# Attention phase: score-weighting queue carried across heads, deferred head output, later loads of V and the gate, log-sum scratch moved to PSUM

A Trainium2 kernel in Tile, reviewed for correctness before it was run.

## The reference

~~~python
import math
import jax, jax.numpy as jnp
from jax import lax
import numpy as np
D_MODEL = 1024
BATCH = 1
SEQ = 1024
DEPTH = 2
DEC_BATCH = 8
DEC_SEQ = 1
PAST_LEN = 1024
PAGE_SIZE = 128
N_A_LAYERS = DEPTH // 2
N_B_LAYERS = DEPTH - N_A_LAYERS
HEAD_DIM = 64
N_HEADS = D_MODEL // HEAD_DIM
ATTN_DIM = N_HEADS * HEAD_DIM
CONV_DIM = D_MODEL
CONV_WIDTH = 31
Q_BLOCK = 128
EPS = 1e-6
kernel_name = "yoco_conformer_conv_fox_decoder_step"
def rmsnorm(x, g):
    xf = x.astype(jnp.float32)
    y = xf * lax.rsqrt(jnp.mean(xf * xf, axis=-1, keepdims=True) + EPS)
    return (y * g.astype(jnp.float32)).astype(x.dtype)
def layernorm(x, g, b):
    xf = x.astype(jnp.float32)
    xc = xf - jnp.mean(xf, axis=-1, keepdims=True)
    y = xc * lax.rsqrt(jnp.mean(xc * xc, axis=-1, keepdims=True) + EPS)
    return (y * g.astype(jnp.float32) + b.astype(jnp.float32)).astype(x.dtype)
def depthwise_causal(u_full, w, b):
    y = lax.conv_general_dilated(
        u_full, w[:, None, :].astype(u_full.dtype), window_strides=(1,), padding='VALID',
        dimension_numbers=('NWC', 'WIO', 'NWC'), feature_group_count=u_full.shape[-1])
    return y + b.astype(y.dtype)
def conv_mixer(x, buf, norm_g, w_in, conv_w, conv_b, ln_g, ln_b, w_out):
    u = rmsnorm(x, norm_g) @ w_in
    a, g, z = jnp.split(u, 3, axis=-1)
    glu = a * jax.nn.sigmoid(g)
    full = jnp.concatenate([buf.astype(glu.dtype), glu], axis=1)
    y = jax.nn.silu(layernorm(depthwise_causal(full, conv_w, conv_b), ln_g, ln_b))
    out = (y * jax.nn.silu(z)) @ w_out
    new_buf = full[:, full.shape[1] - (CONV_WIDTH - 1):]
    return x + out, new_buf
def shared_kv(x, kv_norm, kv_w, kv_fb, k_norm):
    b, t, _ = x.shape
    u = rmsnorm(x, kv_norm) @ kv_w
    k = rmsnorm(u[..., :ATTN_DIM].reshape(b, t, N_HEADS, HEAD_DIM), k_norm)
    v = u[..., ATTN_DIM:2 * ATTN_DIM].reshape(b, t, N_HEADS, HEAD_DIM)
    logf = jax.nn.log_sigmoid((u[..., 2 * ATTN_DIM:] + kv_fb).astype(jnp.float32))
    return k, v, logf
def fox_attend(q, k, v, cq, ck, q_pos, k_pos):
    b, tq, h, d = q.shape
    blk = min(Q_BLOCK, tq)
    nb = tq // blk
    kf = k.astype(jnp.float32)
    vf = v.astype(jnp.float32)
    ckh = jnp.swapaxes(ck, 1, 2)
    qb = jnp.swapaxes(q.reshape(b, nb, blk, h, d), 0, 1)
    cqb = jnp.swapaxes(cq.reshape(b, nb, blk, h), 0, 1)
    pb = q_pos.reshape(nb, blk)
    scale = 1.0 / math.sqrt(d)
    def block(args):
        qi, ci, pi = args
        s = jnp.einsum('bqhd,bkhd->bhqk', qi.astype(jnp.float32), kf) * scale
        s = s + jnp.swapaxes(ci, 1, 2)[..., :, None] - ckh[..., None, :]
        s = jnp.where((k_pos[None, :] <= pi[:, None])[None, None], s, -jnp.inf)
        p = jax.nn.softmax(s, axis=-1)
        return jnp.einsum('bhqk,bkhd->bqhd', p, vf)
    o = lax.map(block, (qb, cqb, pb))
    return jnp.swapaxes(o, 0, 1).reshape(b, tq, h, d).astype(v.dtype)
def fox_mixer(x, k, v, cq, ck, q_pos, k_pos, norm_g, w_in, q_g, w_out):
    b, t, _ = x.shape
    u = rmsnorm(x, norm_g) @ w_in
    q = rmsnorm(u[..., :ATTN_DIM].reshape(b, t, N_HEADS, HEAD_DIM), q_g)
    z = u[..., ATTN_DIM:]
    o = fox_attend(q, k, v, cq, ck, q_pos, k_pos).reshape(b, t, ATTN_DIM)
    return x + (o * jax.nn.silu(z)) @ w_out
def setup_inputs(seed: int = 0) -> dict:
    key = jax.random.key(seed)
    ks = jax.random.split(key, 24)
    n_pages = PAST_LEN // PAGE_SIZE
    n_used = DEC_BATCH * n_pages
    n_pool = n_used + max(1, n_used // 4)
    nrm = jax.random.normal
    f32 = jnp.float32
    page_table = jax.random.permutation(ks[0], n_pool)[:n_used].reshape(DEC_BATCH, n_pages).astype(jnp.int32)
    return {
        'x_prompt': nrm(ks[1], (BATCH, SEQ, D_MODEL), f32),
        'x_sample': nrm(ks[2], (DEC_BATCH, DEC_SEQ, D_MODEL), f32),
        'state_conv': nrm(ks[3], (N_A_LAYERS, DEC_BATCH, CONV_WIDTH - 1, CONV_DIM), f32),
        'cache_k': nrm(ks[4], (n_pool, PAGE_SIZE, N_HEADS, HEAD_DIM), f32),
        'cache_v': nrm(ks[5], (n_pool, PAGE_SIZE, N_HEADS, HEAD_DIM), f32),
        'cache_logf': jax.nn.log_sigmoid(2.0 + 0.5 * nrm(ks[6], (n_pool, PAGE_SIZE, N_HEADS), f32)),
        'page_table': page_table,
        'a_norm': 1.0 + 0.02 * nrm(ks[7], (N_A_LAYERS, D_MODEL), f32),
        'a_w_in': nrm(ks[8], (N_A_LAYERS, D_MODEL, 3 * CONV_DIM), f32) * D_MODEL ** -0.5,
        'a_conv_w': nrm(ks[9], (N_A_LAYERS, CONV_WIDTH, CONV_DIM), f32) * CONV_WIDTH ** -0.5,
        'a_conv_b': 0.02 * nrm(ks[10], (N_A_LAYERS, CONV_DIM), f32),
        'a_ln_g': 1.0 + 0.02 * nrm(ks[11], (N_A_LAYERS, CONV_DIM), f32),
        'a_ln_b': 0.02 * nrm(ks[12], (N_A_LAYERS, CONV_DIM), f32),
        'a_w_out': nrm(ks[13], (N_A_LAYERS, CONV_DIM, D_MODEL), f32) * CONV_DIM ** -0.5,
        'kv_norm': 1.0 + 0.02 * nrm(ks[14], (D_MODEL,), f32),
        'kv_w': nrm(ks[15], (D_MODEL, 2 * ATTN_DIM + N_HEADS), f32) * D_MODEL ** -0.5,
        'kv_fb': 2.0 + 0.5 * nrm(ks[16], (N_HEADS,), f32),
        'k_norm': 1.0 + 0.02 * nrm(ks[17], (HEAD_DIM,), f32),
        'b_norm': 1.0 + 0.02 * nrm(ks[18], (N_B_LAYERS, D_MODEL), f32),
        'b_w_in': nrm(ks[19], (N_B_LAYERS, D_MODEL, 2 * ATTN_DIM), f32) * D_MODEL ** -0.5,
        'q_norm': 1.0 + 0.02 * nrm(ks[20], (N_B_LAYERS, HEAD_DIM), f32),
        'b_w_out': nrm(ks[21], (N_B_LAYERS, ATTN_DIM, D_MODEL), f32) * ATTN_DIM ** -0.5,
    }
def reference(x_prompt, x_sample, state_conv, cache_k, cache_v, cache_logf, page_table,
              a_norm, a_w_in, a_conv_w, a_conv_b, a_ln_g, a_ln_b, a_w_out,
              kv_norm, kv_w, kv_fb, k_norm, b_norm, b_w_in, q_norm, b_w_out):
    xp, xs = x_prompt, x_sample
    bp, tp, _ = xp.shape
    bs, ts, _ = xs.shape
    conv_p, conv_s = [], []
    for layer in range(DEPTH):
        if layer < N_A_LAYERS:
            i = layer
            buf0 = jnp.zeros((bp, CONV_WIDTH - 1, CONV_DIM), xp.dtype)
            xp, nbp = conv_mixer(xp, buf0, a_norm[i], a_w_in[i], a_conv_w[i], a_conv_b[i],
                                 a_ln_g[i], a_ln_b[i], a_w_out[i])
            xs, nbs = conv_mixer(xs, state_conv[i], a_norm[i], a_w_in[i], a_conv_w[i], a_conv_b[i],
                                 a_ln_g[i], a_ln_b[i], a_w_out[i])
            conv_p.append(nbp)
            conv_s.append(nbs)
            if layer == N_A_LAYERS - 1:
                k_p, v_p, logf_p = shared_kv(xp, kv_norm, kv_w, kv_fb, k_norm)
                k_s, v_s, logf_s = shared_kv(xs, kv_norm, kv_w, kv_fb, k_norm)
                c_p = jnp.cumsum(logf_p, axis=1)
                pos_p = jnp.arange(tp)
                past_k = cache_k[page_table].reshape(bs, -1, N_HEADS, HEAD_DIM)
                past_v = cache_v[page_table].reshape(bs, -1, N_HEADS, HEAD_DIM)
                past_f = cache_logf[page_table].reshape(bs, -1, N_HEADS)
                past_len = past_k.shape[1]
                k_all = jnp.concatenate([past_k.astype(k_s.dtype), k_s], axis=1)
                v_all = jnp.concatenate([past_v.astype(v_s.dtype), v_s], axis=1)
                c_all = jnp.cumsum(jnp.concatenate([past_f.astype(jnp.float32), logf_s], axis=1), axis=1)
                c_s = c_all[:, past_len:]
                qpos_s = past_len + jnp.arange(ts)
                kpos_s = jnp.arange(past_len + ts)
        else:
            j = layer - N_A_LAYERS
            xp = fox_mixer(xp, k_p, v_p, c_p, c_p, pos_p, pos_p,
                           b_norm[j], b_w_in[j], q_norm[j], b_w_out[j])
            xs = fox_mixer(xs, k_all, v_all, c_s, c_all, qpos_s, kpos_s,
                           b_norm[j], b_w_in[j], q_norm[j], b_w_out[j])
    conv_prompt = jnp.stack(conv_p, axis=0)
    conv_sample = jnp.stack(conv_s, axis=0)
    return (xp, xs, conv_prompt, conv_sample, k_p, v_p, logf_p, k_s, v_s, logf_s)
_drawn_inputs = setup_inputs
def setup_inputs(seed=0):
    import zlib
    import numpy as np
    out = dict(_drawn_inputs(seed))
    spreads = {}
    factors = {'cache_logf': 3.045,
     'a_norm': 2.683,
     'a_conv_b': 4.118,
     'a_ln_g': 6.66,
     'a_ln_b': 7.886,
     'kv_norm': 2.858,
     'k_norm': 2.854,
     'b_norm': 8.0,
     'q_norm': 8.0}
    for name, (base, spread) in spreads.items():
        noise = np.random.default_rng([zlib.crc32(name.encode()), seed]).standard_normal(out[name].shape)
        drawn = base * np.exp(spread * noise) if base else spread * noise
        out[name] = __import__('jax').numpy.asarray(drawn.astype(out[name].dtype))
    for name, factor in factors.items():
        out[name] = (out[name] * factor).astype(out[name].dtype)
    return out
~~~

## The kernel before

This version passed the check below.

Parts that the change does not touch are left out, as marked.

~~~python
import math
from contextlib import ExitStack
import concourse.bass as bass
import concourse.tile as tile
from concourse import bass_utils, mybir
from concourse.masks import make_identity
from concourse._compat import with_exitstack
F32 = mybir.dt.float32
F32R = mybir.dt.float32r
BF16 = mybir.dt.bfloat16
I32 = mybir.dt.int32
AF = mybir.ActivationFunctionType
ALU = mybir.AluOpType
AX = mybir.AxisListType
PSUM = bass.MemoryType.PSUM
DRAM = bass.MemoryType.DRAM
P = 128
D = 1024
T = 1024
NS = 8
TA = T + NS
KT = D // P
NH = 16
HD = 64
CW = 31
NPG = 8
EPS = 1e-6
CH = [(0, 264), (264, 384), (648, 384)]
CEARLY = 2
FW = 30 + TA
# ... lines 31 to 37 left out
NPOOL = (NP0, NP1, NP2, NP3, NP4, NP4, NP6, NP7)
CSPLIT = 4
NF = 28
APACE0 = (1, 4, 4)
APACE = (4, 5, 4)
ZPACE = 3
SPAST = 0
NX0 = 1
PSB = 4
PSC = 2
LCH = [(0, 128), (128, 128), (256, 256), (512, 256), (768, 256), (1024, 8)]
EARLY = {(13, 0): "a0", (15, 0): "b0"}
ORDER = "g0 a1 a2 o0 b1 a3 b2 o1 a4 b3 o2 a5 b4 o3 b5 o4 o5"
XNP = (2,)
XPC = 4
XPA = 4
CV0 = 512
XB = 8
XA = 4
WB = 5
NLAG = 1
AVB = 2
KINDS = (0, 0, 1, 1, 2, 2, 3, 3)
QNB = 5
# ... lines 62 to 67 left out
APUMP = (AP0, AP1, AP2, AP3, AP4, AP5)
ZPUMP = 5
VDVE = 4
TLAG = 3
SPOS = 2
KHB = 6
TNB = 3
QORD = (0, 4, 1, 5, 2, 6, 3, 7)
PS_S = 2
PS_O = 1
PTB = 3
PHB = 4
VHB = 2
LAGW = 3
PLO = ((0, 0), (0, 2), (1, 0), (1, 6))
OBANK = 0
DEXP = 1
DLO = 1
EXB = 2
TBB = 1
OGV = (0, 1)
PLO2 = ((0, 2), (1, 0), (1, 4))
VHI = 0
VLO = 0
QS = 0
VB = 6
VD = 3
TS = 5
KHD = 6
NRT = 4
ST = 3
FT = 4
VE = 2
LEAD = 16
W0E = 2
THR = 2
CHQ = 1
QW = 2
TPOS = 0
QT = 1
QK = 0
QV = 0
QZ = 0
SMF = (128, 256, 384, 512)
SMS = (384,)
PS_Q = 3
MAN = ""
WPRI = 1
WOPRI = 1
START = "w0 n0 t0 w1 n1 n2"
X0V = 1
DLS = 0
DLT = 6
PAT = "FSFSFSFFSFSFFS"
# ... lines 122 to 126 left out
def tile_step(ctx, tc, xt, st, stT, vecs, cwT, win, wout, wqkv, wf, wbo, hvec, qgf, ck, cv, cf, pt,
              y_p, y_s, conv_p, conv_s, k_p, v_p, lf_p, k_s, v_s, lf_s):
    nc = tc.nc
    V, S, G, PE, SY = nc.vector, nc.scalar, nc.gpsimd, nc.tensor, nc.sync
    cst = ctx.enter_context(tc.tile_pool(name="cst", bufs=1))
    drm = ctx.enter_context(tc.tile_pool(name="drm", bufs=1, space=DRAM))
    vec = cst.tile([P, KT, 6], F32, name="vec")
    SY.dma_start(out=vec, in_=vecs.rearrange("p (k v) -> p k v", k=KT))
    ident = cst.tile([P, P], F32, name="ident")
    make_identity(nc, ident)
    ones = cst.tile([P, P], F32, name="ones")
    V.memset(ones, 1.0)
    eps_t = cst.tile([P, 1], F32, name="eps_t")
# ... lines 140 to 142 left out
    x1_scr = drm.tile([TA, D], F32, name="x1_scr")
    z_scr = drm.tile([KT, P, T], F32, name="z_scr")
    vt_scr = drm.tile([NH, T, P], F32, name="vt_scr")
    qt_scr = drm.tile([2, D, T], F32, name="qt_scr")
    kt_scr = drm.tile([2, D, T], F32, name="kt_scr")
    c_scr = drm.tile([NH, 10, T], F32, name="c_scr")
    qs_scr = drm.tile([NS, D], F32, name="qs_scr")
    hv = cst.tile([P, 2 * HD], F32, name="hv")
    SY.dma_start(out=hv, in_=hvec)
    qg = cst.tile([P, 3], F32, name="qg")
# ... lines 153 to 155 left out
    upper = cst.tile([P, P], F32, name="upper")
    G.affine_select(out=upper, in_=ones, pattern=[[1, P]], compare_op=ALU.is_ge, fill=0.0, base=0, channel_multiplier=-1)
    after = cst.tile([P, P], F32, name="after")
    V.tensor_tensor(out=after, in0=ones, in1=upper, op=ALU.subtract)
    onec = cst.tile([P, 2 * NS - 1], F32, name="onec")
    V.memset(onec, 0.0)
    V.memset(onec[:, NS - 1:NS], 1.0)
    identr = cst.tile([P, P], F32R, name="identr")
    V.tensor_copy(out=identr, in_=ident)
    maskt = cst.tile([P, P], BF16, name="maskt")
    V.memset(maskt, 0.0)
    G.affine_select(out=maskt, in_=maskt, pattern=[[1, P]], compare_op=ALU.is_ge, fill=-1e30, base=0, channel_multiplier=-1)
    identb = cst.tile([P, P], BF16, name="identb")
    make_identity(nc, identb)
    maskb = cst.tile([P, P], BF16, name="maskb")
    V.memset(maskb, 0.0)
    G.affine_select(out=maskb, in_=maskb, pattern=[[-1, P]], compare_op=ALU.is_ge, fill=-1e30, base=0, channel_multiplier=1)
    xs = cst.tile([P, KT, 40], F32R, name="xs")
# ... lines 174 to 188 left out
    def rsqrt_small(sp, v, n, pn, out):
        i = sp.tile([P, n], F32, tag="rq", name="rq_i")
        V.tensor_scalar(out=i[:pn].bitcast(I32), in0=v.bitcast(I32), scalar1=1, scalar2=None, op0=ALU.logical_shift_right)
        y = sp.tile([P, n], F32, tag="rq", name="rq_y")
        V.tensor_scalar(out=y[:pn].bitcast(I32), in0=i[:pn].bitcast(I32), scalar1=-1.0, scalar2=float(0x5F3759DF), op0=ALU.mult, op1=ALU.add)
        for it in range(3):
            a = sp.tile([P, n], F32, tag="rq", name="rq_a")
            V.scalar_tensor_tensor(out=a[:pn], in0=y[:pn], scalar=-0.5, in1=y[:pn], op0=ALU.mult, op1=ALU.mult)
            V.tensor_tensor(out=a[:pn], in0=a[:pn], in1=v, op=ALU.mult)
            y2 = out if it == 2 else sp.tile([P, n], F32, tag="rq", name="rq_y")[:pn]
            V.scalar_tensor_tensor(out=y2, in0=a[:pn], scalar=1.5, in1=y[:pn], op0=ALU.add, op1=ALU.mult)
            y = y2
    pN = ctx.enter_context(tc.tile_pool(name="N", bufs=2))
    class Act:
        def __init__(self, name):
            self.h, self.l = [pN.tile([P, KT, TA], F32R, tag="act", name=name + x) for x in "hl"]
        def hi(self, k, o, n):
            return self.h[:, k, o:o + n]
        def lo(self, k, o, n):
            return self.l[:, k, o:o + n]
    def proj(ps, w, act, o, n):
# ... lines 210 to 215 left out
    with ExitStack() as pa:
        pF = pa.enter_context(tc.tile_pool(name="F", bufs=NF))
        sm = pa.enter_context(tc.tile_pool(name="smA", bufs=4))
        pk = pa.enter_context(ExitStack())
        psB = pk.enter_context(tc.tile_pool(name="psB", bufs=PSB, space=PSUM))
        psC = pk.enter_context(tc.tile_pool(name="psC", bufs=PSC, space=PSUM))
        wk = pk.enter_context(tc.tile_pool(name="wkA", bufs=3))
        xb = [XA]
        def half(name):
            return wk.tile([P, 512], F32, tag="x", name=name, bufs=xb[0])
        def ft(name, dt=F32):
            return pF.tile([P, FW], dt, tag="F", name=name)
        def bank(name):
            return psB.tile([P, 512], F32, tag="b", name=name)
# ... lines 230 to 251 left out
        def xnorm(ci):
            for _, tn, x in xts[ci]:
                sq, v, y = half("sq").bitcast(BF16), sm.tile([P, 1], F32, tag="xv", name="xv"), sm.tile([P, 2], F32, tag="xy", name="xy")
# ... lines 255 to 257 left out
        def xturn(ci):
            o, n = CH[ci]
            for k in range(KT):
                if ci == CO[0] and k >= XPC:
                    ps = psC.tile([P, 1024], F32, tag="acc", name="xps")
# ... lines 263 to 272 left out
        CO = [0, 1, 2]
# ... lines 274 to 286 left out
        cw = sm.tile([P, KT, CW], F32, name="cw", bufs=1)
        SY.dma_start(out=cw, in_=cwT.rearrange("p (k j) -> p k j", k=KT))
        cvo = ft("cvo")[:CW - 1 + NS, :D]
        def conv(c, u, lo, hi):
            m, npool = hi - lo, NPOOL[c]
            y = ys[c] = u
            acc = psC.tile([P, 1024], F32, tag="acc", name="acc")[:, :m]
# ... lines 294 to 313 left out
        def stats(ci):
# ... lines 315 to 317 left out
            mv = sm.tile([P, 2, 2], F32, tag="mv", name="mv")
# ... lines 319 to 321 left out
            for ti, (t0, tn) in enumerate(toks):
                s6 = sm.tile([P, 2, 6], F32, tag="s6", name="s6")
# ... lines 324 to 333 left out
            ve = sm.tile([P, 2], F32, tag="ve", name="ve")
            V.tensor_scalar(out=ve[:, :nt], in0=mv[:, :nt, 1], scalar1=EPS, scalar2=None, op0=ALU.add)
            rs = sm.tile([P, 2], F32, tag="lrs", name="lrs")
            rsqrt_small(sm, ve[:, :nt], nt, P, rs[:, :nt])
            nm = sm.tile([P, 2], F32, tag="lnm", name="lnm")
# ... lines 339 to 375 left out
        rd = sm.tile([P, KT, NS], F32, name="rd", bufs=1)
        def sample_past():
            for hf in range(2):
                t = ft("stt")
                SY.dma_start(out=t[:, :960], in_=stT[:, hf * 960:(hf + 1) * 960])
                for c in range(hf * 4, hf * 4 + 4):
                    pr = wk.tile([P, NS, CW - 1], F32, tag="pr", name="pr", bufs=1)
# ... lines 383 to 400 left out
        for i, cols in enumerate(tiles):
# ... lines 402 to 409 left out
            for oi, ci in enumerate(CO):
                o, n = CH[ci]
                if i < KT:
# ... lines 413 to 421 left out
                    sg = wk.tile([P, 384], F32, tag="w", name="sg", bufs=WB)
# ... lines 423 to 430 left out
                for _ in turn_:
                    pass
                if oi == (NX0 if i == 0 else 0) and i + 1 < len(tiles):
                    with tc.high_priority(offset=WPRI):
                        nxt = [wsplit(win[q], "w") for q in tiles[i + 1]]
# ... lines 436 to 463 left out
        wk = pk.enter_context(tc.tile_pool(name="wkT", bufs=3, reuse_waits="tile"))
        psB = pk.enter_context(tc.tile_pool(name="psT8", bufs=8, space=PSUM, reuse_waits="tile"))
        na = act
        tsum = sm.tile([P, 9], F32, name="tsum", bufs=1)
# ... lines 468 to 470 left out
        def out_tile(hf, t, t0, tn, w):
            cs = slice(hf * 512, (hf + 1) * 512)
            ps = bank("po")
            x1 = half("x1")
            SY.dma_start(out=x1[:tn], in_=xt[t0:t0 + tn, cs])
            if tn == NS:
                for k in range(KT):
# ... lines 478 to 480 left out
            else:
                for k in range(KT):
                    yh, yl = act.hi(k, t0, tn), act.lo(k, t0, tn)
                    PE.matmul(ps[:tn], yh, w[k][:, 0:512], start=(k == 0), stop=False)
                    PE.matmul(ps[:tn], yh, w[k][:, 512:1024], start=False, stop=False)
                    PE.matmul(ps[:tn], yl, w[k][:, 0:512], start=False, stop=(k == KT - 1))
            V.tensor_tensor(out=x1[:tn], in0=ps[:tn], in1=x1[:tn], op=ALU.add)
            SY.dma_start(out=x1_scr[t0:t0 + tn, cs], in_=x1[:tn])
            S.activation(out=ps[:tn], in_=x1[:tn], func=AF.Square, accum_out=(tsum if hf == 0 else tsb)[:tn, t:t + 1])
            return x1
        def normed(t, t0, tn, x1b):
            x1a = half("x1a")
            SY.dma_start(out=x1a[:tn], in_=x1_scr[t0:t0 + tn, 0:512])
            v, y, a = [sm.tile([P, 1], F32, tag="tv", name=nm) for nm in ("tv", "ty", "ta")]
            V.tensor_copy(out=v[:tn], in_=tsum[:tn, t:t + 1])
            token_rstd(v[:tn], tsb[:tn, t:t + 1], y[:tn], a[:tn])
            for hf, x in ((0, x1a), (1, x1b)):
                xn = half("xn")
                S.activation(out=xn[:tn], in_=x[:tn], func=AF.Copy, scale=v[:tn])
                ps = bank("pn")
                for q in range(4):
                    PE.transpose(ps[:, q * P:q * P + tn], xn[:tn, q * P:(q + 1) * P], ident[:tn, :tn])
                src = ps.rearrange("p (q t) -> p q t", q=4)[:, :, 0:tn]
                hi, lo = [z[:, hf * 4:hf * 4 + 4, t0:t0 + tn] for z in (act.h, act.l)]
                S.copy(out=hi, in_=src)
                V.tensor_tensor(out=lo, in0=src, in1=f32(hi), op=ALU.subtract)
        for x in ORDER.split():
            ci = int(x[1:])
# ... lines 509 to 520 left out
        tsb = sm.tile([P, 9], F32, name="tsb", bufs=1)
        prev = []
        for t in toks[:TPOS] + toks[8:] + toks[TPOS:8]:
            prev.append((*t, out_tile(1, *t, wo)))
            if len(prev) > NLAG:
                normed(*prev.pop(0))
        for x in prev:
            normed(*x)
# ... lines 529 to 534 left out
    pD = ctx.enter_context(tc.tile_pool(name="D", bufs=1, reuse_waits="tile"))
    lg = pD.tile([P, 1024], F32, name="lg")
    oT = pD.tile([P, KT, NS], F32, name="oT")
    V.memset(oT, 0.0)
    zS = pD.tile([P, KT, NS], F32, name="zS")
    pti = pD.tile([1, NS * NPG], I32, name="pti")
    SY.dma_start(out=pti, in_=pt.rearrange("(o a) b -> o (a b)", o=1))
    fetched = []
    def fetch(i, *pairs):
# ... lines 544 to 547 left out
        else:
            with tc.issue_after(fetched[-6].ins):
                r = row()
        for out, src, cs in pairs:
            last = SY.dma_start(out=out, in_=src[r].rearrange("o p c -> (o p) c")[:, cs])
        fetched.append(last)
    pat = ctx.enter_context(ExitStack())
    hd = h0 = None
    szs = {}
    def load_qk(h):
        pool = hd if h % 4 > 1 else h0
        q1, q2, k1, k2 = [pool.tile([P, 1024], F32R, tag=nm, name=nm, bufs=2) for nm in ("q1", "q2", "k1", "k2")]
        fs = slice(h * HD, (h + 1) * HD)
        for out, src in ((q1[0:HD], qt_scr[0, fs]), (k1[0:HD], kt_scr[0, fs]), (q1[HD:P], qt_scr[1, fs]), (k1[HD:P], kt_scr[0, fs]),
                         (q2[0:HD], qt_scr[0, fs]), (k2[0:HD], kt_scr[1, fs]), (q2[HD:HD + 4], c_scr[h, 0:4]), (k2[HD:HD + 6], c_scr[h, 4:10])):
            SY.dma_start(out=f32(out), in_=src)
        return q1, q2, k1, k2
    def load_rest(h):
        vh = hd.tile([P, 8, P], F32R, tag="vh", name="vh", bufs=VHB)
        SY.dma_start(out=f32(vh), in_=vt_scr[h].rearrange("(i p) f -> p i f", p=P))
        hp, e = divmod(h, 2)
        if e == 0:
            sz = szs[hp] = ld.tile([P, T], F32, tag="sz", name="sz", bufs=1)
            SY.dma_start(out=sz, in_=z_scr[hp])
        return vh
    qk0 = []
    def load0():
        nonlocal h0
        h0 = pat.enter_context(tc.tile_pool(name="h0", bufs=2, side="right", reuse_waits="tile"))
        qk0.extend([load_qk(0), load_qk(1)])
    done, folded, side, gating = [], [], [], [0]
    def values(a, b, pool, kb, ab, bank, small=None, psA=None):
        def fold(s_, av):
            while not bank:
                yield
            n = FT
            while n > 0:
                yield
                n -= 1 + gating[0]
# ... lines 587 to 592 left out
        for s_ in range(a, b):
            while s_ // 4 not in done or s_ - ab >= a and s_ - ab not in folded:
                yield
            av = pool.tile([P, D], F32, tag="av", name="av", bufs=ab)
# ... lines 597 to 600 left out
            a2 = av[:, 512:1024] if psA is None else psA.tile([P, 512], F32, tag="a2", name="a2")
            for g in range(NPG):
                i = s_ * NPG + g
                vt = [pool.tile([P, 512], F32, tag="kh", name="vt", bufs=kb) for _ in range(2)]
# ... lines 605 to 616 left out
    def pump2(n):
        while n > 0 and later_work:
            try:
                next(later_work[0])
                n -= 1
            except StopIteration:
                later_work.pop(0)
    def tick():
        for x in list(side):
            if next(x, x) is x:
                side.remove(x)
    with ExitStack() as pb:
        pR = ExitStack()
        pX = pR.enter_context(tc.tile_pool(name="X", bufs=1, side="right", reuse_waits="tile"))
        pY = pR.enter_context(tc.tile_pool(name="Y", bufs=1, side="right", reuse_waits="tile"))
        pW = pb.enter_context(tc.tile_pool(name="W", bufs=1, reuse_waits="tile"))
        wk = pb.enter_context(tc.tile_pool(name="wkB", bufs=2, reuse_waits="tile"))
        sm = pb.enter_context(tc.tile_pool(name="smB", bufs=4, reuse_waits="tile"))
        psB = pb.enter_context(tc.tile_pool(name="psB1", bufs=6, space=PSUM, reuse_waits="tile"))
        psm = pb.enter_context(tc.tile_pool(name="psM", bufs=1, space=PSUM, reuse_waits="tile"))
        smb = psm.tile([P, 512], F32, name="smb")
# ... lines 638 to 643 left out
        psA = pb.enter_context(tc.tile_pool(name="psA", bufs=1, space=PSUM, reuse_waits="tile"))
        def bank(name):
            return psB.tile([P, 512], F32, tag="b", name=name)
        def big(name, dt=F32):
            return pX.tile([P, TA], dt, tag="big", name=name, bufs=3)
        samples(na)
        wfr = pX.tile([P, 512], F32, tag="hsq", name="wfr", bufs=2)[:, 0:128].rearrange("p (k h) -> p k h", k=KT)
        SY.dma_start(out=wfr, in_=wf.rearrange("p (k h) -> p k h", k=KT))
        wfs = sm.tile([P, KT, 48], F32R, name="wfs", bufs=1)
        V.memset(f32(wfs), 0.0)
        for k in range(KT):
            S.activation(out=wfs[:, k, 0:NH], in_=wfr[:, k], func=AF.Copy, scale=vec[:, k, 4:5])
            V.scalar_tensor_tensor(out=wfs[:, k, 32:48], in0=wfr[:, k], scalar=vec[:, k, 4:5], in1=f32(wfs[:, k, 0:NH]), op0=ALU.mult, op1=ALU.subtract)
        lf = sm.tile([P, 9, NH], F32, name="lf", bufs=1)
        def gates():
            lfx = big("lfx")
            yield
            for o, n in CH:
                ps = bank("pf")
                for k in range(KT):
                    PE.matmul(ps[0:48, :n], wfs[:, k], na.hi(k, o, n), start=(k == 0), stop=False)
                    PE.matmul(ps[0:48, :n], wfs[:, k], na.lo(k, o, n), start=False, stop=(k == KT - 1))
                t = pX.tile([NH, 384], F32, tag="hsq", name="lft", bufs=2)
                S.copy(out=t[:, :n], in_=ps[32:48, :n])
                V.scalar_tensor_tensor(out=lfx[0:NH, o:o + n], in0=ps[0:NH, :n], scalar=qg[0:NH, 1:2], in1=t[:, :n], op0=ALU.add, op1=ALU.add)
                yield
            yield
            pl = bank("pl")
            for i in range(9):
                tn = min(P, TA - i * P)
                PE.transpose(pl[:tn, i * NH:(i + 1) * NH], lfx[0:NH, i * P:i * P + tn], ident[:NH, :NH])
            yield
            lw = big("lgw")
            x, e, d, sv, s2 = [lw[:, i * 144:(i + 1) * 144].rearrange("p (a b) -> p a b", a=9) for i in range(5)]
            V.memset(x, 0.0)
            V.tensor_copy(out=x[:, 0:8], in_=pl[:, 0:128].rearrange("p (a b) -> p a b", a=8))
            V.tensor_copy(out=x[:NS, 8], in_=pl[:NS, 128:144])
            V.scalar_tensor_tensor(out=e, in0=x, scalar=-1.0, in1=x, op0=ALU.mult, op1=ALU.max)
            S.activation(out=e, in_=e, func=AF.Exp, scale=-1.0)
            V.tensor_scalar(out=d, in0=e, scalar1=2.0, scalar2=None, op0=ALU.add)
            V.reciprocal(out=d, in_=d)
# ... lines 685 to 693 left out
            SY.dma_start(out=lf_s.rearrange("s o h -> s (o h)"), in_=lf[:NS, 8])
            yield from [None] * 4
            cf_ = big("cumf")
            for hf in range(2):
# ... lines 698 to 708 left out
            V.tensor_copy(out=chi[:NH, :T], in_=cf_[:NH, :T])
            V.tensor_tensor(out=clo[:NH, :T], in0=cf_[:NH, :T], in1=f32(chi[:NH, :T]), op=ALU.subtract)
            for r, t in ((0, chi), (1, clo)):
                SY.dma_start(out=c_scr[:, r, :], in_=f32(t[:NH, :T]))
# ... lines 713 to 721 left out
        def wpieces(src, gain, eng=SY):
            ws = []
            for k in range(KT):
                raw = pW.tile([P, 512], F32, tag="wraw", name="wraw", bufs=3)
                eng.dma_start(out=raw, in_=src[k])
                w = pW.tile([P, 1024], F32R, tag="wp", name="wp", bufs=15)
# ... lines 728 to 736 left out
        def head_rstd(src, pn, nh, out):
            n = nh * HD
            sq = pX.tile([P, 512], F32, tag="hsq", name="hsq", bufs=2)
            v, y2, a = [small(8)[:pn, :nh] for c in "vya"]
            w, y = [sm.tile([P, 8], F32, tag="hw", name="hw" + c)[:pn, :nh] for c in "vy"]
# ... lines 742 to 750 left out
        def token_tile(kind, half, t, ps):
            cs = slice(half * 512, (half + 1) * 512)
            if kind == 2:
                vo = wk.tile([P, 512], F32, tag="qn", name="vo", bufs=QNB)
                S.copy(out=vo, in_=ps)
                for x in range(2):
                    vx = pY.tile([P, 512], F32R, tag="tn", name="vx", bufs=TNB).rearrange("p (h a d) -> p h a d", h=4, a=2)
# ... lines 758 to 767 left out
            qn = wk.tile([P, 512], F32, tag="qn", name="qn", bufs=QNB)
# ... lines 769 to 773 left out
            if kind:
                kn = pY.tile([P, 512], F32, tag="kn", name="kn", bufs=1)
# ... lines 776 to 779 left out
        def turned():
# ... lines 781 to 784 left out
            hi, lo = [pY.tile([P, 512], F32R, tag="tn", name=nm, bufs=TNB) for nm in ("tnh", "tnl")]
# ... lines 786 to 789 left out
        def sample(kind, half, ws):
# ... lines 791 to 795 left out
            t = wk.tile([NS, 512], F32, tag="qn", name="st", bufs=QNB)
            S.copy(out=t, in_=ps[32:40])
            src = wk.tile([NS, 512], F32, tag="qn", name="sr", bufs=QNB)
# ... lines 799 to 806 left out
        def keys(half, a=0, b=NS):
            cs = slice(half * 512, (half + 1) * 512)
            for s_ in range(a, b):
                qb = pY.tile([P, 512], F32, tag="qb", name="qb", bufs=2)
                SY.dma_start(out=qb, in_=qs_scr[s_:s_ + 1, cs].broadcast_to([P, 512]))
                for g in range(NPG):
                    i = s_ * NPG + g
                    kt = pW.tile([P, 512], F32, tag="kh", name="kh", bufs=KHB)
# ... lines 815 to 818 left out
        fl = pY.tile([P, 1024], F32, name="fl")
        def page_gates():
# ... lines 821 to 824 left out
            ptf = sm.tile([P, P], F32, tag="mb", name="ptf", bufs=2)[0:1, 0:NS * NPG]
# ... lines 826 to 829 left out
            num = sm.tile([P, 1], F32, name="num", bufs=1)
            V.tensor_scalar(out=num, in0=pg[:, 64:65], scalar1=-1.0, scalar2=None, op0=ALU.add)
            oh = sm.tile([P, P], F32, tag="mb", name="oh", bufs=2)[:, 0:NS * NPG]
# ... lines 833 to 864 left out
        def spread(src, name):
            dm = sm.tile([NS, NS, NH], F32, tag="dm", name="dm" + name, bufs=2)
            V.tensor_tensor(out=dm, in0=src.unsqueeze(1).broadcast_to([NS, NS, NH]), in1=ident[:NS, :NS].unsqueeze(2).broadcast_to([NS, NS, NH]), op=ALU.mult)
            return dm.rearrange("p s h -> p (s h)")
        m1 = sm.tile([P, NS], F32, name="m1", bufs=1)
        V.memset(m1, 0.0)
        rp = sm.tile([P, P], F32, name="rp", bufs=1)
        ln = sm.tile([NS, NH], F32, name="lnew", bufs=1)
# ... lines 873 to 877 left out
        def softmax(hf):
# ... lines 879 to 894 left out
            mx = sm.tile([NS, NH], F32, name="mx", bufs=1)
            V.tensor_reduce(out=mx, in_=pm[:NS, 0:P].rearrange("p (g h) -> p h g", g=NPG), axis=AX.X, op=ALU.max)
            V.tensor_tensor(out=mx, in0=mx, in1=ln, op=ALU.max)
            le = sm.tile([NS, NH], F32, name="le", bufs=1)
# ... lines 899 to 904 left out
            mb = sm.tile([P, 64], F32, tag="mb", name="mb", bufs=2)
# ... lines 906 to 917 left out
            rb = sm.tile([P, 64], F32, tag="mb", name="rb", bufs=2)
# ... lines 919 to 928 left out
            den = sm.tile([NS, NH], F32, name="den", bufs=1)
# ... lines 930 to 934 left out
        def new_row():
            while not lns or len(pieces_) < 6:
                yield
            ln = lns[0]
            nv = [wk.tile([NS, 512], F32, tag="qn", name="nv", bufs=QNB) for _ in range(2)]
            for x in range(2):
                SY.dma_start(out=nv[x], in_=rows_s[2][:, x * 512:x * 512 + 512])
                V.tensor_tensor(out=heads(nv[x]), in0=heads(nv[x]), in1=over_d(ln[:, x * 8:x * 8 + 8], NS, 8), op=ALU.mult)
            yield from hop(NRT)
            pot = bank("pot")
            for k in range(KT):
# ... lines 946 to 948 left out
        def gate(half, ws):
            for j in range(4):
                f = half * 4 + j
                for o, n in ((0, 512), (512, 256), (768, 264)):
                    pz = bank("pz")
                    for k in range(KT):
                        PE.matmul(pz[:, :n], ws[k][:, j * P:(j + 1) * P], na.hi(k, o, n), start=(k == 0), stop=False)
                        PE.matmul(pz[:, :n], ws[k][:, j * P:(j + 1) * P], na.lo(k, o, n), start=False, stop=False)
                        PE.matmul(pz[:, :n], ws[k][:, 512 + j * P:512 + (j + 1) * P], na.hi(k, o, n), start=False, stop=(k == KT - 1))
                    m = min(n, T - o)
                    zt = wk.tile([P, 512], F32, tag="qn", name="zt", bufs=QNB)
                    S.activation(out=zt[:, :m], in_=pz[:, :m], func=AF.Silu)
                    (S if QZ else SY).dma_start(out=z_scr[f][:, o:o + m], in_=zt[:, :m])
                    if turn:
                        turned()
                    if o + n > T:
                        S.activation(out=zS[:, f], in_=pz[:, m:n], func=AF.Silu)
                pump2(ZPUMP)
                tick()
            while half and (later_work or side):
                pump2(1)
                tick()
        counts = []
        def counted(hf):
            counts.append(hf)
            yield from ()
        def started(hf):
            while len(pieces_) < 4 or hf not in counts or hf and 0 not in done:
                yield
            yield from softmax(hf)
        pieces_ = []
        order = [(KINDS[i], KINDS[:i].count(KINDS[i])) for i in range(8)]
# ... lines 981 to 983 left out
        nxt = wpieces(wqkv[0], 5, (SY, S, G)[QW])
        for n_, (kind, half) in enumerate(order):
            ws, nxt = nxt, None
            if n_ + 1 < len(order):
# ... lines 988 to 1005 left out
            for t in range(8):
                if t == SPOS and n_:
                    sample(kind, half, ws)
                    pieces_.append(n_)
                if t == SPOS and n_ == 1:
                    later_work.extend([keys(0, 4, 6), keys(1, 0, 4), counted(0), keys(0, 6, NS), keys(1, 4, NS), counted(1), values(0, VB, pW, KHB, AVB, [bank], small, psA)])
                ps = bank("pq")
                for k in range(KT):
                    PE.matmul(ps, na.hi(k, t * P, P), ws[k][:, 0:512], start=(k == 0), stop=False)
                    PE.matmul(ps, na.hi(k, t * P, P), ws[k][:, 512:1024], start=False, stop=False)
                    PE.matmul(ps, na.lo(k, t * P, P), ws[k][:, 0:512], start=False, stop=(k == KT - 1))
                token_tile(kind, half, t, ps)
                while len(turn) > TLAG:
                    turned()
                if n_ == 0 and t < 3:
                    pass
                elif kind < 2 and THR < len(chain):
                    with tc.issue_after(chain[-1 - THR].ins):
                        pump2(APUMP[n_])
# ... lines 1025 to 1029 left out
    with pat:
        ld = pat.enter_context(tc.tile_pool(name="ld", bufs=2, reuse_waits="tile"))
        hd = pat.enter_context(tc.tile_pool(name="hd", bufs=1, reuse_waits="tile"))
        wk = pat.enter_context(tc.tile_pool(name="wkC", bufs=2, reuse_waits="tile"))
        sm = pat.enter_context(tc.tile_pool(name="smC", bufs=4, reuse_waits="tile"))
        psS = pat.enter_context(tc.tile_pool(name="psS", bufs=PS_S, space=PSUM, reuse_waits="tile"))
        psO = pat.enter_context(tc.tile_pool(name="psO", bufs=PS_O, space=PSUM, reuse_waits="tile"))
        psQ = pat.enter_context(tc.tile_pool(name="psQ", bufs=PS_Q, space=PSUM, reuse_waits="tile"))
        def qbank(name):
            if OBANK:
                return psO.tile([P, 512], F32, tag="o", name=name)
            return psQ.tile([P, 512], F32, tag="q", name=name)
        ogs = {}
        off_ = []
        def put_off(n, f):
            off_.append([n, f])
        def catch_up(n=1):
            for x in list(off_):
                x[0] -= n
# ... lines 1049 to 1051 left out
        def first(h, q1, q2, k1, k2):
            nm = sm.tile([P, 8], F32, tag="nm", name="nm")
            sr = sm.tile([P, 8], F32, tag="sr", name="sr")
            for qi in QORD:
                nk = (qi + 1) * P
                qsl = slice(qi * P, (qi + 1) * P)
                ss = qbank("ss") if nk in SMF else psS.tile([P, 1024], F32, tag="s", name="ss")
                for b0 in range(0, nk, 512):
                    w = min(512, nk - b0)
                    lastb = b0 + w == nk
                    PE.matmul(ss[:, b0:b0 + w], q1[:, qsl], k1[:, b0:b0 + w], start=True, stop=False)
                    PE.matmul(ss[:, b0:b0 + w], q2[0:HD + 4, qsl], k2[0:HD + 4, b0:b0 + w], start=False, stop=not lastb)
                    if lastb:
                        PE.matmul(ss[:, qsl], identb, maskb, start=False, stop=True)
                V.tensor_reduce(out=nm[:, qi:qi + 1], in_=ss[:, :nk], axis=AX.X, op=ALU.max, negate=True)
                def expsum(ss=ss, nk=nk, qi=qi):
                    S.activation(out=ss[:, :nk], in_=ss[:, :nk], func=AF.Exp, bias=nm[:, qi:qi + 1], accum_out=sr[:, qi:qi + 1])
                put_off(DEXP, expsum)
                catch_up()
                if qi % 4 == 3:
                    put_off(DEXP + DLS, lambda qi=qi: logsum(h, qi // 4, nm, sr, q2))
                yield nk
        def logsum(h, c, nm, sr, q2):
            cs = slice(c * 4, c * 4 + 4)
            S.activation(out=sr[:, cs], in_=sr[:, cs], func=AF.Ln)
            V.tensor_tensor(out=nm[:, cs], in0=nm[:, cs], in1=sr[:, cs], op=ALU.subtract)
            lc = sm.tile([P, 8], F32R, tag="lc", name="lc")
            V.tensor_copy(out=lc[:, 0:4], in_=nm[:, cs])
            V.tensor_tensor(out=lc[:, 4:8], in0=nm[:, cs], in1=f32(lc[:, 0:4]), op=ALU.subtract)
            def turn():
                ps = qbank("lt")
                PE.transpose(f32r(ps[0:8, 0:P]), lc, identr)
                lt = sm.tile([8, P], F32, tag="lt", name="lt")
                S.copy(out=lt, in_=ps[0:8, 0:P])
                for a in range(2):
                    SY.dma_start(out=f32(q2[HD + 4 + a:HD + 5 + a, c * 512:(c + 1) * 512]).rearrange("a (t q) -> a t q", t=4), in_=lt[4 * a:4 * a + 4])
            put_off(DLT, turn)
        def second(h, q1, q2, k1, k2, vh):
            hp, e = divmod(h, 2)
            if e == 0:
                ogs[hp] = wk.tile([P, T], F32, tag="og", name="og", bufs=1)
            og = ogs[hp]
            queue = []
            def weigh(c, po, pieces, ph, pl):
                for j, q0, off, w in pieces:
                    last = j == 4 * c + 3
                    ov = po[:, q0 - c * 512:512]
                    PE.matmul(ov, vh[:, j], ph[:, off:off + w], start=(j == 0), stop=False)
                    PE.matmul(ov, vh[:, j], pl[:, off:off + w], start=False, stop=last)
                if pieces[-1][0] == 4 * c + 3:
                    tb = wk.tile([HD, 512], F32, tag="tb", name="tb", bufs=TBB)
                    S.copy(out=tb, in_=po[HD:P])
                    V.tensor_tensor(out=og[e * HD:(e + 1) * HD, c * 512:(c + 1) * 512], in0=po[0:HD], in1=tb, op=ALU.add)
            for c in range(2):
                po = psO.tile([P, 512], F32, tag="o", name="po")
                for j0 in range(0, 4 * c + 4, 2):
                    pieces, off = [], 0
                    for j in (j0, j0 + 1):
                        q0 = max(j * P, c * 512)
                        pieces.append((j, q0, off, (c + 1) * 512 - q0))
                        off += pieces[-1][3]
                    st = qbank("st") if off in SMS else psS.tile([P, 1024], F32, tag="s", name="st")
                    for j, q0, o, w in pieces:
                        js, qs = slice(j * P, (j + 1) * P), slice(q0, q0 + w)
                        diag = j >= 4 * c
                        PE.matmul(st[:, o:o + w], k1[:, js], q1[:, qs], start=(o % 512 == 0), stop=False)
                        PE.matmul(st[:, o:o + w], k2[0:HD + 6, js], q2[0:HD + 6, qs], start=False, stop=not diag)
                    for o in range(0, off, 512):
                        ds = [y for j, q0, y, w in pieces if j >= 4 * c and o <= y < o + 512]
                        if len(ds) == 2:
                            PE.matmul(st[:, o:o + 512].rearrange("p (a b) -> p a b", a=2)[:, :, 0:P], identb, maskt.unsqueeze(1).broadcast_to([P, 2, P]), start=False, stop=True)
                        elif ds:
                            PE.matmul(st[:, ds[0]:ds[0] + P], identb, maskt, start=False, stop=True)
                    pt_, ph, pl = [wk.tile([P, 1024], dt, tag=nm, name=nm, bufs=b) for nm, dt, b in (("pt", F32, PTB), ("ph", F32R, PHB), ("pl", F32R, PHB))]
                    S.activation(out=pt_[:, :off], in_=st[:, :off], func=AF.Exp)
                    pool_copy(ph[:, :off], pt_[:, :off])
                    def low(off=off, pt_=pt_, ph=ph, pl=pl, plo=(c, j0) in (PLO2 if e else PLO)):
                        (G if plo else V).tensor_tensor(out=pl[:, :off], in0=pt_[:, :off], in1=f32(ph[:, :off]), op=ALU.subtract)
                    put_off(DLO, low)
                    catch_up()
                    queue.append((c, po, pieces, ph, pl))
                    if len(queue) > LAGW:
                        weigh(*queue.pop(0))
                    yield off
            catch_up(99)
            for q in queue:
                weigh(*q)
            if e:
                for a, b in ((0, 512), (512, 1024)):
                    (V if a // 512 in OGV else G).tensor_tensor(out=og[:, a:b], in0=og[:, a:b], in1=szs[hp][:, a:b], op=ALU.mult)
                for a, b in ((0, 512), (512, T)):
                    S.copy(out=oa.hi(hp, a, b - a), in_=og[:, a:b])
                    V.tensor_tensor(out=oa.lo(hp, a, b - a), in0=og[:, a:b], in1=f32(oa.hi(hp, a, b - a)), op=ALU.subtract)
        hs = list(qk0)
        vhs = []
        table("natural_log_exp_and_others")
        oa = Act("o")
        def firsts():
            for h in range(NH):
                for i, x in enumerate(first(h, *hs[h])):
                    yield x
                    if h == 0 and i == 0:
                        vhs.append(load_rest(0))
                    if h == 0 and i == 2:
                        hs.append(load_qk(2))
        def seconds():
            for h in range(NH):
                if h + 1 < NH:
                    vhs.append(load_rest(h + 1))
                if h + 3 < NH:
                    hs.append(load_qk(h + 3))
                yield from second(h, *hs[h], vhs[h])
        if MAN:
            pat.enter_context(tc.manual_schedule(engines={getattr(mybir.EngineType, e) for e in MAN.split()}))
        fs_, ss_, n = firsts(), seconds(), 0
        for _ in range(LEAD):
            next(fs_)
        while True:
            x = next(fs_, None) if PAT[n % len(PAT)] == "F" else None
            n += 1
            if x is None and next(ss_, None) is None:
                break
        catch_up(99)
    with ExitStack() as po_:
        wk = po_.enter_context(tc.tile_pool(name="wkD", bufs=2, reuse_waits="tile"))
        psD = po_.enter_context(tc.tile_pool(name="psD", bufs=8, space=PSUM, reuse_waits="tile"))
        def dbank(name):
            return psD.tile([P, 512], F32, tag="b", name=name)
        ysv = y_s.rearrange("s o f -> s (o f)")
        def wrows(hf, k):
            raw = wk.tile([P, 512], F32, tag="wr", name="wbr", bufs=4)
            SY.dma_start(out=raw, in_=wbo[k][:, hf * 512:(hf + 1) * 512])
            w = wk.tile([P, 1024], F32R, tag="wb", name="wb", bufs=16)
            S.copy(out=w[:, 0:512], in_=raw)
            G.tensor_tensor(out=w[:, 512:1024], in0=raw, in1=f32(w[:, 0:512]), op=ALU.subtract)
            return w
        def resid(hf, t0, tn):
            x = wk.tile([P, 512], F32, tag="xr", name="xr", bufs=10)
            SY.dma_start(out=x[:tn], in_=x1_scr[t0:t0 + tn, hf * 512:(hf + 1) * 512])
            return x
        def part(ps, w, k, t):
            ts = slice(t * P, (t + 1) * P)
            PE.matmul(ps, oa.hi(k, t * P, P), w[:, 0:512], start=(k == 0), stop=False)
            PE.matmul(ps, oa.hi(k, t * P, P), w[:, 512:1024], start=False, stop=False)
            PE.matmul(ps, oa.lo(k, t * P, P), w[:, 0:512], start=False, stop=(k == KT - 1))
        def finish(hf, t, ps, x):
            V.tensor_tensor(out=x, in0=ps, in1=x, op=ALU.add)
            SY.dma_start(out=y_p[0, t * P:(t + 1) * P, hf * 512:(hf + 1) * 512], in_=x)
        def samples_done():
            V.tensor_tensor(out=oT, in0=oT, in1=zS, op=ALU.mult)
            os_ = wk.tile([P, KT, 40], F32R, name="os_", bufs=1)
            V.memset(f32(os_), 0.0)
            V.tensor_copy(out=os_[:, :, 0:NS], in_=oT)
            V.tensor_tensor(out=os_[:, :, 32:40], in0=oT, in1=f32(os_[:, :, 0:NS]), op=ALU.subtract)
            return os_
        def sample_out(hf, ws, os_):
# ... lines 1208 to 1230 left out
        for t in range(8):
            if t == TS:
                while later_work or side:
                    pump2(1)
                    tick()
# ... lines 1236 to 1246 left out
_OUTS = [((1, 1024, 1024), 'float32'), ((8, 1, 1024), 'float32'), ((1, 1, 30, 1024), 'float32'),
         ((1, 8, 30, 1024), 'float32'), ((1, 1024, 16, 64), 'float32'), ((1, 1024, 16, 64), 'float32'),
         ((1, 1024, 16), 'float32'), ((8, 1, 16, 64), 'float32'), ((8, 1, 16, 64), 'float32'), ((8, 1, 16), 'float32')]
def kernel(**inputs):
    import numpy as np
    import concourse.bacc as _bacc
    from concourse.bass_utils import run_bass_kernel_spmd as _run
    g = {k: np.asarray(v) for k, v in inputs.items()}
    c_ = np.ascontiguousarray
# ... lines 1256 to 1273 left out
    qgf = c_(np.stack([np.tile(g['q_norm'][0], 2), np.tile(g['kv_fb'], P // NH), np.tile(g['k_norm'], 2)], axis=1))
# ... lines 1275 to 1279 left out
    args = [nc.dram_tensor(k, a.shape, mybir.dt.from_np(a.dtype), kind="ExternalInput").ap() for k, a in arrays.items()]
    for i, (shape, dt) in enumerate(_OUTS):
        args.append(nc.dram_tensor(f"out_{i}_dram", shape, mybir.dt.from_np(np.dtype(dt)), kind="ExternalOutput").ap())
# ... lines 1283 to 1287 left out
~~~

## The change

The change removes the drain at the end of every head in the prompt attention. The queue of pending value matmuls now lives outside `second`, so weighting of one head overlaps the scores of the next, and the gated output is emitted by `heads_out` through the put-off list. V and the gate are loaded later to suit the new lifetimes. `logsum` works in the spent score bank `ss`, so that `nm` and `sr` are no longer overwritten.

~~~diff
--- before.py
+++ after.py
@@ -564,13 +564,12 @@
         return q1, q2, k1, k2
     def load_rest(h):
         vh = hd.tile([P, 8, P], F32R, tag="vh", name="vh", bufs=VHB)
         SY.dma_start(out=f32(vh), in_=vt_scr[h].rearrange("(i p) f -> p i f", p=P))
-        hp, e = divmod(h, 2)
-        if e == 0:
-            sz = szs[hp] = ld.tile([P, T], F32, tag="sz", name="sz", bufs=1)
-            SY.dma_start(out=sz, in_=z_scr[hp])
         return vh
+    def load_z(hp):
+        sz = szs[hp] = ld.tile([P, T], F32, tag="sz", name="sz", bufs=1)
+        SY.dma_start(out=sz, in_=z_scr[hp])
     qk0 = []
     def load0():
         nonlocal h0
         h0 = pat.enter_context(tc.tile_pool(name="h0", bufs=2, side="right", reuse_waits="tile"))
@@ -1068,31 +1067,31 @@
                     S.activation(out=ss[:, :nk], in_=ss[:, :nk], func=AF.Exp, bias=nm[:, qi:qi + 1], accum_out=sr[:, qi:qi + 1])
                 put_off(DEXP, expsum)
                 catch_up()
                 if qi % 4 == 3:
-                    put_off(DEXP + DLS, lambda qi=qi: logsum(h, qi // 4, nm, sr, q2))
+                    put_off(DEXP + DLS, lambda qi=qi, ss=ss: logsum(h, qi // 4, nm, sr, q2, ss))
                 yield nk
-        def logsum(h, c, nm, sr, q2):
+        def logsum(h, c, nm, sr, q2, ss):
             cs = slice(c * 4, c * 4 + 4)
-            S.activation(out=sr[:, cs], in_=sr[:, cs], func=AF.Ln)
-            V.tensor_tensor(out=nm[:, cs], in0=nm[:, cs], in1=sr[:, cs], op=ALU.subtract)
+            S.activation(out=ss[:, 0:4], in_=sr[:, cs], func=AF.Ln)
+            V.tensor_tensor(out=ss[:, 4:8], in0=nm[:, cs], in1=ss[:, 0:4], op=ALU.subtract)
             lc = sm.tile([P, 8], F32R, tag="lc", name="lc")
-            V.tensor_copy(out=lc[:, 0:4], in_=nm[:, cs])
-            V.tensor_tensor(out=lc[:, 4:8], in0=nm[:, cs], in1=f32(lc[:, 0:4]), op=ALU.subtract)
+            V.tensor_copy(out=lc[:, 0:4], in_=ss[:, 4:8])
+            V.tensor_tensor(out=lc[:, 4:8], in0=ss[:, 4:8], in1=f32(lc[:, 0:4]), op=ALU.subtract)
             def turn():
                 ps = qbank("lt")
                 PE.transpose(f32r(ps[0:8, 0:P]), lc, identr)
                 lt = sm.tile([8, P], F32, tag="lt", name="lt")
                 S.copy(out=lt, in_=ps[0:8, 0:P])
                 for a in range(2):
                     SY.dma_start(out=f32(q2[HD + 4 + a:HD + 5 + a, c * 512:(c + 1) * 512]).rearrange("a (t q) -> a t q", t=4), in_=lt[4 * a:4 * a + 4])
             put_off(DLT, turn)
+        queue = []
         def second(h, q1, q2, k1, k2, vh):
             hp, e = divmod(h, 2)
             if e == 0:
                 ogs[hp] = wk.tile([P, T], F32, tag="og", name="og", bufs=1)
             og = ogs[hp]
-            queue = []
             def weigh(c, po, pieces, ph, pl):
                 for j, q0, off, w in pieces:
                     last = j == 4 * c + 3
                     ov = po[:, q0 - c * 512:512]
@@ -1101,8 +1100,11 @@
                 if pieces[-1][0] == 4 * c + 3:
                     tb = wk.tile([HD, 512], F32, tag="tb", name="tb", bufs=TBB)
                     S.copy(out=tb, in_=po[HD:P])
                     V.tensor_tensor(out=og[e * HD:(e + 1) * HD, c * 512:(c + 1) * 512], in0=po[0:HD], in1=tb, op=ALU.add)
+                    if c and e:
+                        put_off(0, lambda: heads_out(hp, og, 0))
+                        put_off(1, lambda: heads_out(hp, og, 512))
             for c in range(2):
                 po = psO.tile([P, 512], F32, tag="o", name="po")
                 for j0 in range(0, 4 * c + 4, 2):
                     pieces, off = [], 0
@@ -1128,21 +1130,17 @@
                     def low(off=off, pt_=pt_, ph=ph, pl=pl, plo=(c, j0) in (PLO2 if e else PLO)):
                         (G if plo else V).tensor_tensor(out=pl[:, :off], in0=pt_[:, :off], in1=f32(ph[:, :off]), op=ALU.subtract)
                     put_off(DLO, low)
                     catch_up()
-                    queue.append((c, po, pieces, ph, pl))
+                    queue.append(lambda c=c, po=po, pieces=pieces, ph=ph, pl=pl: weigh(c, po, pieces, ph, pl))
                     if len(queue) > LAGW:
-                        weigh(*queue.pop(0))
+                        queue.pop(0)()
                     yield off
-            catch_up(99)
-            for q in queue:
-                weigh(*q)
-            if e:
-                for a, b in ((0, 512), (512, 1024)):
-                    (V if a // 512 in OGV else G).tensor_tensor(out=og[:, a:b], in0=og[:, a:b], in1=szs[hp][:, a:b], op=ALU.mult)
-                for a, b in ((0, 512), (512, T)):
-                    S.copy(out=oa.hi(hp, a, b - a), in_=og[:, a:b])
-                    V.tensor_tensor(out=oa.lo(hp, a, b - a), in0=og[:, a:b], in1=f32(oa.hi(hp, a, b - a)), op=ALU.subtract)
+        def heads_out(hp, og, a):
+            b = a + 512
+            V.tensor_tensor(out=og[:, a:b], in0=og[:, a:b], in1=szs[hp][:, a:b], op=ALU.mult)
+            S.copy(out=oa.hi(hp, a, 512), in_=og[:, a:b])
+            V.tensor_tensor(out=oa.lo(hp, a, 512), in0=og[:, a:b], in1=f32(oa.hi(hp, a, 512)), op=ALU.subtract)
         hs = list(qk0)
         vhs = []
         table("natural_log_exp_and_others")
         oa = Act("o")
@@ -1155,13 +1153,16 @@
                     if h == 0 and i == 2:
                         hs.append(load_qk(2))
         def seconds():
             for h in range(NH):
-                if h + 1 < NH:
-                    vhs.append(load_rest(h + 1))
                 if h + 3 < NH:
                     hs.append(load_qk(h + 3))
-                yield from second(h, *hs[h], vhs[h])
+                for i, x in enumerate(second(h, *hs[h], vhs[h])):
+                    yield x
+                    if i == 0 and h % 2:
+                        load_z(h // 2)
+                    if i == 3 and h + 1 < NH:
+                        vhs.append(load_rest(h + 1))
         if MAN:
             pat.enter_context(tc.manual_schedule(engines={getattr(mybir.EngineType, e) for e in MAN.split()}))
         fs_, ss_, n = firsts(), seconds(), 0
         for _ in range(LEAD):
@@ -1170,8 +1171,11 @@
             x = next(fs_, None) if PAT[n % len(PAT)] == "F" else None
             n += 1
             if x is None and next(ss_, None) is None:
                 break
+        catch_up(99)
+        while queue:
+            queue.pop(0)()
         catch_up(99)
     with ExitStack() as po_:
         wk = po_.enter_context(tc.tile_pool(name="wkD", bufs=2, reuse_waits="tile"))
         psD = po_.enter_context(tc.tile_pool(name="psD", bufs=8, space=PSUM, reuse_waits="tile"))
~~~

## The check

The check is the build for the chip, then a run in the instruction-level simulator with its race detector on. The run must end, and the outputs must be finite and agree with the reference within bounds. The ways it can end:

A. it passes
B. a data race: two accesses to the same memory (SBUF, PSUM or DRAM) that nothing orders, a PSUM bank conflict among them
C. a semaphore race: a wait that different increments can meet, or an increment or clear that is not ordered with a wait and can change what the wait sees
D. deadlock or hang: instructions wait on each other for ever, whether the build finds the cycle, the simulator stops, or the run times out
E. NaN or inf turns up in an output or on the way
F. wrong values: finite, but they differ from the reference by more than the check allows
G. a read of memory that was never written or still holds another tile's data, or an access out of bounds
H. the build refuses the kernel: no space, an operand or instruction that the hardware rules do not allow, or a check of the builder such as low-precision accumulation
I. the chip stops the program with an error

## The review, before the run

**Schedule.** `LEAD` is 16. `PAT` holds 8 F and 6 S, so cycle k runs `first` of head k+2 beside `second` of head k. Each F step and each S step calls `catch_up()` once. In `second` that call comes after the step's score matmuls. The firing test in `catch_up` is not shown. The new pair `put_off(0, …)` and `put_off(1, …)` is only staggered if an entry fires below zero, so that reading is used here.

**q2 rows 68 and 69 (least trusted).** `turn` writes `q2[HD + 4 + a…]` by DMA. `second` reads `q2[0:HD + 6, qs]`. The framework orders accesses as the code issues them, so `turn` must be issued before the read. `logsum` waits two steps after its F step, and `turn` with `DLT = 6` waits seven more.
- Head 0: the c=1 turn fires at F16, just before S0.
- Heads 1 to 14: the turns fire at positions 6 and 7 of the cycle before their `second`, which is safe.
- Head 15: its firsts run in cycle 13, and after that only S steps call `catch_up`.
  - qi=3 is at position 11, and its `logsum` fires in S5 of head 13 (position 13).
  - The turn counter is then 5,4,3,2,1,0 over S0 to S5 of head 14, and −1 in S0 of head 15.
  - S0 of head 15 has already issued its matmul on `q2[0:70, 0:512]`.
  - The c=1 turn fires in S1 of head 15, before S2 reads columns 512 onward, so only c=0 is late.

The old `catch_up(99)` at the end of `second` for head 14 forced this turn out in time. The change deletes it. `load_qk` writes only rows 0:68 of q2, so rows 68 and 69 of head 15's tile have no earlier writer. The slot last held head 11 (pool `hd`, two buffers), so those bytes belong to an earlier tile. The later DMA is merely ordered behind the read. If the hidden test were `<= 0`, this turn would fire in S4 of head 14 and all would be well.

**ss as scratch.** The `ss` of qi=3 comes from psQ (3 slots), and in the steady part only the S5 `st` is taken before its `logsum`. The `ss` of qi=7 comes from psS (2 slots), and at most one other psS tile is taken first. No slot cycle arises. The exp precedes the Ln in the list. The subtract has one PSUM input, within the one-tensor limit of the Trainium skill's "PSUM — Partial Sum Buffer" page. The writes are fp32, and the next matmul there uses `start=True`.

**Queue closures.** `weigh` is bound per call of `second`, so `vh`, `og`, `e` and `hp` belong to the right head. The lambda's defaults freeze the rest.

**ph, pl, po.** Step s is weighed at s+3, so four ph and pl are live against `PHB = 4`. `low` fires one step later, well before. The one po slot is drained in S2 of the next head and first rewritten in S3.

**og (one slot).** `heads_out` runs in the two `catch_up` calls after S2 of the next head. In the tail these are S3 and S4. The next og is first written by the weigh in S4, after that step's `catch_up`.

**sz (one slot).** `load_z(hp)` is issued after the first step of the odd head. It is read in the following even head, before the next load.

**vh (two slots).** `load_rest(h + 1)` is issued as S4 of head h begins. Head h−1 was last weighed in S2 of head h, and head h+1 is first weighed in its own S3.

**Tail.** `catch_up(99)`, queue drain and `catch_up(99)` cover the last `low`, the last three weighs and both `heads_out` calls of pair 7. No turn is left by then.

**q1, k1, k2 reuse.** Head h+3 takes the slots of head h−1, whose score matmuls are all issued by then. Queued weighs do not read them.

**Numerics.** The log-sum arithmetic is unchanged.

Chances: A 0.19, B 0.02, C 0.01, D 0.03, E 0.02, F 0.05, G 0.65, H 0.02, I 0.01.

Forecast: G

## The result

The version read memory that it had not written, or went out of bounds.

~~~text
RuntimeError: Attempt to read data for sbuf tensor q2_13960 (id: 1713) accessed memory that's potentially conflicting with
  - q2_13150 (line 559, id: 1585)
~~~

## The repair

A later version passed the same check. Against the failing version:

~~~diff
--- before.py
+++ after.py
@@ -1078,19 +1078,19 @@
             V.tensor_copy(out=lc[:, 0:4], in_=ss[:, 4:8])
             V.tensor_tensor(out=lc[:, 4:8], in0=ss[:, 4:8], in1=f32(lc[:, 0:4]), op=ALU.subtract)
             def turn():
                 ps = qbank("lt")
                 PE.transpose(f32r(ps[0:8, 0:P]), lc, identr)
                 lt = sm.tile([8, P], F32, tag="lt", name="lt")
                 S.copy(out=lt, in_=ps[0:8, 0:P])
                 for a in range(2):
                     SY.dma_start(out=f32(q2[HD + 4 + a:HD + 5 + a, c * 512:(c + 1) * 512]).rearrange("a (t q) -> a t q", t=4), in_=lt[4 * a:4 * a + 4])
-            put_off(DLT, turn)
+            put_off(DLT if h < NH - 1 else 0, turn)
         queue = []
         def second(h, q1, q2, k1, k2, vh):
             hp, e = divmod(h, 2)
             if e == 0:
                 ogs[hp] = wk.tile([P, T], F32, tag="og", name="og", bufs=1)
             og = ogs[hp]
             def weigh(c, po, pieces, ph, pl):
                 for j, q0, off, w in pieces:
                     last = j == 4 * c + 3
~~~

## Why

**The lines.** The removed `catch_up(99)` at the end of `second` was what forced out the c=0 `turn` of head 15 in time. Two kept delays, `put_off(DEXP + DLS, …)` for `logsum` and `put_off(DLT, turn)`, were long enough to need it. `turn` is the only writer of q2 rows 68 and 69: `load_qk` fills `q2[0:HD]` and `q2[HD:HD + 4]`, which are rows 0 to 67. `second` reads `q2[0:HD + 6, qs]`, rows 0 to 69.

**The step counts.** `PAT` has 14 positions, 8 F and 6 S, and each step calls `catch_up()` once. `LEAD = 16` places `first` of head k+2 in the same cycle as `second` of head k. The test that fires an entry is in lines left out. The counts below assume it fires when the counter drops below zero.

For a head in the steady part, qi=3 comes at position 11.
- `logsum` is entered there with 1, after that step's `catch_up`, and fires at position 13.
- `turn` then starts at 6 and needs seven more steps.
- The next cycle has 14 steps, so `turn` fires at position 6, well before the head's own `second`.

Head 15 is the last head, so after its firsts the F positions yield nothing and become S steps.
- Its `first` runs in cycle 13, and `logsum` for c=0 fires in S5 of head 13.
- Only the six S steps of head 14 follow, which take the counter to 5, 4, 3, 2, 1, 0.
- S0 of head 15 issues its matmul on `q2[0:HD + 6, qs]` first and calls `catch_up()` afterwards. Only then does `turn` fire.

Seven steps were needed and six were there. The c=1 turn fires in S1 of head 15, ahead of S2, which is the first step to read columns 512 and up.

**The message.** At the S0 read, rows 68 and 69 of columns 0 to 511 had no writer through head 15's tile. Their bytes still belonged to the earlier q2 tile in the slot. The report names two q2 tiles, and its "line 559" is the `pool.tile` line of `load_qk` by the line numbers of the diff. Heads 11 and 15 both use pool `hd`, so the older tile would be head 11's. The message prints no head numbers.

In the version before, the drain of each head ran when the generator resumed after that head's S5. By the same count, the drain after head 13, ahead of S0 of head 14, already fired the c=0 turn of head 15 and its c=1 `logsum`. The drain after head 14, ahead of S0 of head 15, fired the c=1 turn. The same delays were therefore harmless.

**The repair.** Its one changed line is `put_off(DLT if h < NH - 1 else 0, turn)`. With 0, the c=0 turn of head 15 fires in S0 of head 14 and the c=1 turn in S1 of head 14. Both DMA writes are now issued before the first read in code order, and the framework orders the read behind them. This cures the fault: the right data is in place, and no check has been loosened. By the count, only the c=0 half needed it.

The other parts of the change stay as they were in the version that passed: the queue shared across heads, `heads_out`, `load_z`, the later `load_rest`, and `ss` as scratch. They have nothing to do with the fault.

**Not settled.** The firing test is not printed. Under a `<= 0` test this turn would have fired in S4 of head 14, so the failure and the one-line repair both speak for the reading used here. A drain before the last head, or a smaller `DLT` for all heads, should also work (not run).

## On a chip

Yes, by the code: the chip has no notion of tile ownership, so S0 of head 15 would add the log-sum rows left in that slot by an earlier head, and the weights of key tile 0 for queries 0 to 511 and of key tile 1 for queries 128 to 511 would be wrongly normalised, and nothing in the printed code would report it. The late DMA would merely be ordered behind that read. This rests on the code and was not run on a chip.

## The review in hindsight

The review was right in letter and cause. The deciding step was to follow `turn` for the last head separately, where "after that only S steps call `catch_up`", and to write the counter out over six steps against the seven needed. It then named the deleted line: "The old `catch_up(99)` at the end of `second` for head 14 forced this turn out in time." It also stated the assumption about the hidden firing test and what the other reading would give, which the result and the repair have since answered.

Two statements are slightly off. The drain that forced out the c=0 turn was the one at the end of head 13, which ran before S0 of head 14; the drain for head 14 forced out the c=1 turn. The cause is the same, since the change deletes both. Also, "Heads 1 to 14: the turns fire at positions 6 and 7" does not hold for head 1, whose firsts fall inside the 16 lead steps. Its turns fire at positions 7 and 8 of cycle 0. That is still long before its `second`, so nothing hung on it.

## What to carry to other kernels

When a flush at the end of each trip is removed, list every deferred action it used to force out, and recount each delay against its first reader. Do the count separately for the last trip: once one of two interleaved producers runs dry, the same delay in steps spans more of the other's work. Where part of a tile is filled only by a deferred write, a late write leaves the reader with the slot's former contents, since a framework that orders accesses as the code issues them puts the write after the read.
